# A change to a kernel

A Trainium2 kernel in Tile. Each change is traced through the code before it is run; then its result is given, and at the end why.

## The inputs

From the reference program:

~~~python
D_MODEL = 1024
BATCH = 1
SEQ = 1024
DEPTH = 1
CTX_LEN = 256
GRID_W = 64
D_CONV = 1024
CONV_W = 3
N_HEADS = 8
DK = 64
DV = 128
D_MLSTM = N_HEADS * DV
D_FF = 4 * D_MODEL
CHUNK = 128
N_DIR = 2
N_BRANCH = 2
EPS = 1e-6
STATE_SPLITS = (N_HEADS * DK, D_MLSTM, N_DIR * N_HEADS, N_DIR * N_HEADS)
REST_SPLITS = (N_HEADS * DK, D_MLSTM, D_CONV, D_CONV, D_CONV, N_BRANCH * D_MODEL)
COL_SPLITS = STATE_SPLITS + REST_SPLITS
D_IN = sum(COL_SPLITS)
N_STATE_COLS = sum(STATE_SPLITS)
COL_OFFSETS = tuple(np.cumsum(COL_SPLITS)[:-1].tolist())
STATE_OFFSETS = tuple(np.cumsum(STATE_SPLITS)[:-1].tolist())
F_GATE_OFFSET = N_HEADS * DK + D_MLSTM + N_DIR * N_HEADS
kernel_name = "hybrid_conv_mlstm_prefix_dit"
_drawn_inputs = setup_inputs
def setup_inputs(seed: int = 0) -> dict:
    key = jax.random.key(seed)
    ks = jax.random.split(key, 20)
    def nrm(k, shape, s):
        return jax.random.normal(k, shape, jnp.float32) * s
    b_in = nrm(ks[7], (DEPTH, D_IN), 0.02)
    b_in = b_in.at[:, F_GATE_OFFSET:F_GATE_OFFSET + N_DIR * N_HEADS].add(
        jnp.tile(jnp.linspace(3.0, 6.0, N_HEADS), N_DIR))
    return {
        "x": nrm(ks[0], (BATCH, SEQ, D_MODEL), 1.0),
        "c": nrm(ks[1], (BATCH, D_MODEL), 1.0),
        "ctx": nrm(ks[2], (BATCH, CTX_LEN, D_MODEL), 1.0),
        "c_ctx": nrm(ks[3], (D_MODEL,), 1.0),
        "w_mod": nrm(ks[4], (DEPTH, D_MODEL, 6 * D_MODEL), 0.5 * D_MODEL ** -0.5),
        "b_mod": nrm(ks[5], (DEPTH, 6 * D_MODEL), 0.02),
        "norm1_w": 1.0 + nrm(ks[6], (DEPTH, D_MODEL), 0.02),
        "w_in": nrm(ks[8], (DEPTH, D_MODEL, D_IN), D_MODEL ** -0.5),
        "b_in": b_in,
        "conv_w": nrm(ks[9], (DEPTH, CONV_W, D_CONV), 0.5),
        "mlstm_norm_w": 1.0 + nrm(ks[10], (DEPTH, D_MLSTM), 0.02),
        "w_conv_out": nrm(ks[11], (DEPTH, D_CONV, D_MODEL), D_CONV ** -0.5),
        "w_mlstm_out": nrm(ks[12], (DEPTH, D_MLSTM, D_MODEL), D_MLSTM ** -0.5),
        "w_out": nrm(ks[13], (DEPTH, D_MODEL, D_MODEL), D_MODEL ** -0.5),
        "norm2_w": 1.0 + nrm(ks[14], (DEPTH, D_MODEL), 0.02),
        "w_ff1": nrm(ks[15], (DEPTH, D_MODEL, D_FF), D_MODEL ** -0.5),
        "w_ff2": nrm(ks[16], (DEPTH, D_FF, D_MODEL), D_FF ** -0.5),
        "final_norm_w": 1.0 + nrm(ks[17], (D_MODEL,), 0.02),
    }
def setup_inputs(seed=0):
    import zlib
    import numpy as np
    out = dict(_drawn_inputs(seed))
    spreads = {}
    factors = {'ctx': 24.792,
     'c_ctx': 27.344,
     'norm1_w': 6.798,
     'mlstm_norm_w': 64.0,
     'norm2_w': 48.784,
     'final_norm_w': 8.045,
     'w_mlstm_out': 3.082}
    for name, (base, spread) in spreads.items():
        noise = np.random.default_rng([zlib.crc32(name.encode()), seed]).standard_normal(out[name].shape)
        drawn = base * np.exp(spread * noise) if base else spread * noise
        out[name] = __import__('jax').numpy.asarray(drawn.astype(out[name].dtype))
    for name, factor in factors.items():
        out[name] = (out[name] * factor).astype(out[name].dtype)
    return out
~~~

## The kernel

This version passes the check below. Parts that the changes do not touch are left out, as marked.

~~~python
from contextlib import ExitStack
import concourse.bass as bass
import concourse.tile as tile
from concourse import mybir
from concourse._compat import with_exitstack
F32 = mybir.dt.float32
F32R = mybir.dt.float32r
AF = mybir.ActivationFunctionType
ALU = mybir.AluOpType
PSUM = bass.MemoryType.PSUM
P = 128
D = 1024
KT = 8
T = 1024
TT = 8
NCTX = 2
H = 8
NF = 32
EPS = 1e-6
NPG = 37
NPG2 = 4
PUMP = 1000.0
F32N = (11, 13, 15)
MOD_RATE = 0.16
U_K, U_Q, U_O, U_X, U_GC, U_GB, U_MA, U_MB = 0, 4, 8, 16, 24, 32, 40, 48
NUNIT = 56
COLS = {}
_off = 0
for _name, _n in (("unit_b", NUNIT), ("n1", 8), ("n2", 8), ("mn", 8), ("cw", 24), ("bmod", 48), ("c2", 16)):
    COLS[_name] = (_off, _n)
    _off += _n
NCOL = _off
CST = {}
_off = 0
for _name, _n in (("ident", 128), ("mask", 256), ("ones", 128), ("ident2", 128), ("flip", 128), ("dsel", 128), ("t2", 64), ("tri", 256), ("e", 8), ("sel", 16), ("selt", 128), ("selc", 16), ("selct", 32), ("ec", 2), ("comb", 2)):
    if _name == "ident2":
        NCST0 = _off
    CST[_name] = (_off, _n)
    _off += _n
NCST = _off
@with_exitstack
def tile_block(ctx: ExitStack, tc: tile.TileContext, x, cx, w_mod, w_v0, w_v, w_unit, w_conv, w_mls, w_o, w_f1, w_f2, cols_d, rows_d, cst_d, out):
    nc = tc.nc
    V, A, G, PE, SY = nc.vector, nc.scalar, nc.gpsimd, nc.tensor, nc.sync
    cpool = ctx.enter_context(tc.tile_pool(name="cpool", bufs=1))
    dpool = ctx.enter_context(tc.tile_pool(name="dpool", bufs=1, space=bass.MemoryType.DRAM))
    pg = ctx.enter_context(tc.tile_pool(name="pg", bufs=NPG))
    ws = ctx.enter_context(tc.tile_pool(name="ws", bufs=2))
    def dma(dst, src, pin=True):
        i = SY.dma_start(dst, src)
        if pin:
            tc.keep_in_program_order(i)
    uid = [0]
    def nm(s):
        uid[0] += 1
        return f"{s}_{uid[0]}"
    def page(shape, dt=F32, name="pg"):
        return pg.tile(shape, dt, tag="pg", name=nm(name))
    def half(name):
        return ws.tile([P, 512], F32, tag="half", name=nm(name), bufs=4)
    cols = cpool.tile([P, NCOL], F32, name="cols")
    cst0 = cpool.tile([P, NCST0], F32, name="cst0")
    cst1 = page([P, NCST - NCST0], name="cst1")
    def col(name, i=0, n=1):
        o = COLS[name][0] + i
        return cols[:, o : o + n]
    def C(name):
        o, n = CST[name]
        if o < NCST0:
            return cst0[:, o : o + n]
        return cst1[:, o - NCST0 : o - NCST0 + n]
    ident, flip = C("ident"), C("flip")
    mask = C("mask").rearrange("p (d t) -> p d t", d=2)
    def split(src, hi, lo, eng_hi=None, eng_lo=None, pin=False):
        a = V.tensor_copy(hi, src) if eng_hi is V else A.activation(hi, src, AF.Copy)
        if pin:
            tc.keep_in_program_order(a)
        b = (eng_lo or G).tensor_tensor(lo, src, hi.bitcast(F32), op=ALU.subtract)
        if pin:
            tc.keep_in_program_order(b)
    def load_w_now(src, eng_lo=None, eng_hi=None):
        n = 1024
        st = ws.tile([P, n], F32, tag="wst", name=nm("wst"))
        dma(st, src, pin=False)
        hi = ws.tile([P, n], F32R, tag="whi", name=nm("whi"))
        lo = ws.tile([P, n], F32R, tag="wlo", name=nm("wlo"))
        split(st, hi, lo, eng_hi, eng_lo)
        return hi, lo
    stream, ready = [], []
    def fetch(n=1):
        while stream and len(ready) < n:
            ready.append(load_w_now(*stream.pop(0)))
    def take():
        fetch(1)
        w = ready.pop(0)
        fetch(1)
        return w
    pumps = []
    credit = [0.0]
    def pump_one():
        while pumps:
            try:
                next(pumps[0])
                return
            except StopIteration:
                pumps.pop(0)
    def pump(ns):
        credit[0] += ns
        while credit[0] >= PUMP:
            credit[0] -= PUMP
            pump_one()
    def drain():
        while pumps:
            pump_one()
    dma(cols, cols_d)
    ps_es = ExitStack()
    wm = ps_es.enter_context(tc.tile_pool(name="wm", bufs=2))
    psg = ps_es.enter_context(tc.tile_pool(name="psg", bufs=3, space=PSUM))
    psm = ps_es.enter_context(tc.tile_pool(name="psm", bufs=1, space=PSUM))
    def bank(tag="g"):
        if tag == "g":
            return psg.tile([P, 512], F32, tag="g", name=nm("psg"))
        return psm.tile([P, 512], F32, tag=tag, name=nm("ps" + tag), bufs=2 if tag == "o" else 1)
    sig = cpool.tile([P, 16], F32, name="sig")
    A.activation(sig, col("c2", 0, 16), AF.Sigmoid)
    sil = cpool.tile([P, 8, 2], F32, name="sil")
    V.tensor_tensor(sil, col("c2", 0, 16).rearrange("p (v k) -> p k v", v=2), sig.rearrange("p (v k) -> p k v", v=2), op=ALU.mult)
    silr = cpool.tile([P, 8, 4], F32R, name="silr")
    V.tensor_copy(silr[:, :, 0:2], sil)
    V.tensor_tensor(silr[:, :, 2:4], sil, silr[:, :, 0:2].bitcast(F32), op=ALU.subtract)
    sil4 = cpool.tile([P, 8, 4], F32, name="sil4")
    V.memset(sil4, 0.0)
    V.tensor_copy(sil4[:, :, 0:2], sil)
    eps_c = cpool.tile([P, 1], F32, name="eps_c")
    V.memset(eps_c, EPS)
    xs = {}
    def load_x(t, src):
        xt = page([P, D], name="x")
        dma(xt, src)
        return xt
    def wide(st, eng_hi=None, eng_lo=None):
        hi, lo = page([P, 1024], F32R, "whi"), page([P, 1024], F32R, "wlo")
        split(st, hi, lo, eng_hi, eng_lo, pin=True)
        return hi, lo
    def load_wide(src, **kw):
        st = page([P, 1024], name="wst")
        dma(st, src)
        return wide(st, **kw)
    def load_wide_s(src, **kw):
        st = ws.tile([P, 1024], F32, tag="wst", name=nm("wst"))
        dma(st, src)
        return wide(st, **kw)
    dma(cst0, cst_d[:, :NCST0])
    def rstd_of(xt, scratch):
        ss = ws.tile([P, 1], F32, tag="ss", name=nm("ss"))
        A.activation(scratch, xt, AF.Square, accum_out=ss)
        sd = ws.tile([P, 1], F32, tag="sd", name=nm("sd"))
        A.activation(sd, ss, AF.Sqrt, bias=eps_c, scale=1.0 / D)
        rs = ws.tile([P, 1], F32, tag="rs", name=nm("rs"))
        V.reciprocal(rs, sd)
        return rs
    xT = [page([P, 2, 512], name="xT") for _ in range(4)]
    def hat(t):
        xh = page([P, D], name="xh")
        rs = rstd_of(xs[t], xh)
        V.tensor_scalar(xh, xs[t], rs, None, op0=ALU.mult)
        xs[t] = xh
    def features(tiles, ks, put):
        for k in ks:
            b = bank(("m0", "m1")[k % 2])
            for j, t in enumerate(tiles):
                PE.transpose(b[:, j * P : (j + 1) * P], xs[t][:, k * P : (k + 1) * P], ident)
            put(k, b[:, : len(tiles) * P])
    comb = ws.tile([4, 2], F32, tag="comb", name="comb", bufs=1)
    dma(comb, cst_d[0:4, CST["comb"][0] : CST["comb"][0] + 2])
    mcol = bank("u")
    for n in range(16):
        st, k = divmod(n, KT)
        if k == 0:
            mrow = [bank("o" if st == 0 else "g") for _ in range(2)]
        src = w_mod[k * P : (k + 1) * P, st * D : (st + 1) * D]
        w = page([P, D], name="wmod")
        dma(w, src)
        if n in F32N:
            ops = [(sil4[:, k, :], w)]
        else:
            hi, lo = [ws.tile([P, D], F32R, tag=t_, name=nm(t_)) for t_ in ("whi", "wlo")]
            split(w, hi, lo, eng_lo=V, pin=True)
            ops = [(silr[:, k, :], hi), (silr[:, k, :], lo)]
        for hf in range(2):
            for i, (a, b) in enumerate(ops):
                PE.matmul(mrow[hf][0:4, :], a, b[:, hf * 512 : hf * 512 + 512], start=k == 0 and i == 0, stop=k == KT - 1 and i == len(ops) - 1)
        if n < 4:
            xs[n] = load_x(n, x[n * P : (n + 1) * P, :])
            hat(n)
        if 5 <= n < 13:
            features(range(0, 4), [n - 5], lambda k, b: A.copy(xT[k // 2][:, k % 2, :], b))
        if n == 10:
            wk0 = load_wide_s(w_unit[U_K], eng_lo=V)
        if n == 13:
            wq0 = load_wide_s(w_unit[U_Q], eng_lo=V)
        if k == KT - 1:
            for hf in range(2):
                r = half("mrow")[0:4, :]
                (A.copy if hf else V.tensor_copy)(r, mrow[hf][0:4, :])
                for i in range(4):
                    o = st * 16 + hf * 8 + i * 2
                    PE.matmul(mcol[:, o : o + 2], r[:, i * P : (i + 1) * P], comb, start=True, stop=True)
    for t in range(4, 8):
        xs[t] = load_x(t, x[t * P : (t + 1) * P, :])
    mcs = mcol[:, 0:32].rearrange("p (s k v) -> p v s k", s=2, v=2)
    mod1 = cpool.tile([P, 2, 2, 8], F32, name="mod1")
    for v in range(2):
        V.tensor_tensor(mod1[:, v], mcs[:, v], col("bmod", 0, 16).rearrange("p (s k) -> p s k", s=2), op=ALU.add)
        V.scalar_tensor_tensor(mod1[:, v, 1], mod1[:, v, 1], 1.0, col("n1", 0, 8), op0=ALU.add, op1=ALU.mult)
    hh_ = [page([P, T], F32R, "hh") for _ in range(KT)]
    hl_ = [page([P, T], F32R, "hl") for _ in range(KT)]
    def modulate_split(src, hi, lo, sh, sc, i, keep=None):
        n = src.free_size()
        tmp = keep if keep is not None else half("mtmp")[:, :n]
        V.tensor_scalar(tmp, src, sc, sh, op0=ALU.mult, op1=ALU.add)
        if hi is not None:
            A.activation(hi, tmp, AF.Copy)
            (G if i % 2 else V).tensor_tensor(lo, tmp, hi.bitcast(F32), op=ALU.subtract)
    def mod_x(k, src, g):
        sl = slice(g * 512, g * 512 + 512)
        modulate_split(src, hh_[k][:, sl], hl_[k][:, sl], mod1[:, 0, 0, k : k + 1], mod1[:, 0, 1, k : k + 1], k)
    for k in range(KT):
        mod_x(k, xT[k // 2][:, k % 2, :], 0)
    hch = [page([P, 1024], F32R, "hch") for _ in range(2)]
    hcl = [page([P, 1024], F32R, "hcl") for _ in range(2)]
    def cs_(k):
        return slice((k % 4) * 256, (k % 4) * 256 + 256)
    PASS = ((0, 0), (0, 1), (1, 0))
    def gemm_unit(w, act, rate=1.0):
        o = [bank(), bank()]
        for hf in range(2):
            for k in range(KT):
                for i, (a, b) in enumerate(PASS):
                    PE.matmul(o[hf], w[a][:, k * P : (k + 1) * P], act[b][k][:, hf * 512 : hf * 512 + 512], start=k == 0 and i == 0, stop=k == KT - 1 and i == 2)
                pump(650 * rate)
        return o
    hT = (hh_, hl_)
    def gemm_half(w, act, hf, o):
        for k in range(KT):
            for i, (a, b) in enumerate(PASS):
                for w_, o_ in zip(w, o):
                    PE.matmul(o_, w_[a][:, k * P : (k + 1) * P], act[b][k][:, hf * 512 : hf * 512 + 512], start=k == 0 and i == 0, stop=k == KT - 1 and i == 2)
    kb8 = cpool.tile([P, 4], F32, name="kb8")
    V.tensor_scalar(kb8, col("unit_b", U_K, 4), 0.125, None, op0=ALU.mult)
    def evac_k(p, kT, o, hf):
        A.activation(kT[:, hf * 512 : hf * 512 + 512], o, AF.Identity, bias=kb8[:, p : p + 1], scale=0.125)
    def evac_q(p, q2, o, hf):
        for hh in range(2):
            for dd in range(2):
                A.activation(
                    q2[hf][dd * 64 : dd * 64 + 64, hh, :], o[hh * 64 : hh * 64 + 64, :],
                    AF.Identity, bias=col("unit_b", U_Q + p)[hh * 64 : hh * 64 + 64, :],
                )
    for p in range(1, 4):
        stream += [(w_v[p - 1, :, 0:1024],), (w_v[p - 1, :, 1024:2048], V), (w_unit[U_K + p],), (w_unit[U_Q + p],)]
    stream += [(w_unit[U_O + h],) for h in range(H)]
    for n in range(KT):
        stream += [(w_unit[U_MB + n],), (w_mls[n],)]
    for j in range(KT):
        stream += [(w_unit[U_X + j],), (w_unit[U_GC + j],), (w_unit[U_GB + j],)]
    for n in range(KT):
        stream += [(w_unit[U_MA + n],), (w_conv[n],)]
    for _ in range(2):
        stream += [(w_o[hf, q], V if q % 2 else G) for hf in range(2) for q in range(4)]
    stream += [(w_f1[f],) for f in range(2, NF)]
    gb = wm.tile([P, 32], F32, name="gb", bufs=1)
    dma(gb, rows_d[0:1, 1024:1056].to_broadcast([P, 32]))
    gz = wm.tile([P, 2, 160], F32, tag="e", name="gz")
    def begin_v(p):
        n = 288 if p == 0 else 256
        kper = 3 if p == 0 else 4
        vb = wm.tile([P, 256], F32, tag="vb", name=nm("vb"), bufs=1)
        dma(vb, rows_d[0:1, p * 256 : p * 256 + 256].to_broadcast([P, 256]), pin=p == 0)
        wts = {}
        for i0 in range(0, KT, kper):
            kn = min(kper, KT - i0)
            if p == 0:
                st = ws.tile([P, 1024], F32, tag="wst", name=nm("v0s"))[:, : kper * n].rearrange("p (k n) -> p k n", n=n)
                dma(st[:, :kn, :], w_v0[:, i0 : i0 + kn, :])
                hi, lo = [ws.tile([P, kper, n], F32R, tag=t_, name=nm(t_)) if i0 < 2 * kper else page([P, kper, n], F32R, t_) for t_ in ("whi", "wlo")]
                split(st[:, :kn, :], hi[:, :kn, :], lo[:, :kn, :], eng_lo=V, pin=True)
            else:
                if i0 == 0:
                    fetch(2)
                hi, lo = ready.pop(0)
                hi = hi.rearrange("p (k n) -> p k n", n=256)
                lo = lo.rearrange("p (k n) -> p k n", n=256)
            for k in range(kn):
                wts[i0 + k] = (hi[:, k, :], lo[:, k, :])
        va = [page([P, 2, 4, 129], name="va") for _ in range(2)]
        vc = wm.tile([P, 2, 2, 129], F32, tag="vc", name=nm("vc"), bufs=1)
        for t_ in va:
            tc.keep_in_program_order(G.memset(t_[:, :, :, 128:129], 1.0))
        G.memset(vc[:, :, :, 128:129], 1.0)
        return va, vc, vb, wts, n
    def chunk_v(p, c, vs):
        va, vc, vb, wts, n = vs
        o = bank()
        for k in range(KT):
            if c < 8:
                acts = [hT[i][k][:, c * P : (c + 1) * P] for i in range(2)]
            else:
                cc = (k % 4) * 256 + (c - 8) * P
                acts = [(hch, hcl)[i][k // 4][:, cc : cc + P] for i in range(2)]
            for i, (a, b) in enumerate(((0, 0), (0, 1), (1, 0))):
                PE.matmul(o[:, :n], acts[a], wts[k][b], start=k == 0 and i == 0, stop=k == KT - 1 and i == 2)
            if k % 4 == 3:
                pump(1300)
        dst = va[c // 4][:, :, c % 4, 0:128] if c < 8 else vc[:, :, c - 8, 0:128]
        V.tensor_tensor(dst, o[:, 0:256].rearrange("p (h v) -> p h v", h=2), vb.rearrange("p (h v) -> p h v", h=2), op=ALU.add)
        if p == 0:
            for i in range(2):
                gd_ = (gz[:, i, 0:128].rearrange("p (d c h) -> p d c h", d=2, c=8)[:, :, c] if c < 8 else gz[:, i, 128:160].rearrange("p (d c h) -> p d c h", d=2, c=2)[:, :, c - 8])
                s_ = slice(i * 16, i * 16 + 16)
                V.tensor_tensor(gd_, o[:, 256 + i * 16 : 272 + i * 16].rearrange("p (d h) -> p d h", d=2), gb[:, s_].rearrange("p (d h) -> p d h", d=2), op=ALU.add)
    def proj_v(p):
        vs = begin_v(p)
        for c in (8, 9, 0, 1, 2, 3, 4, 5, 6, 7):
            chunk_v(p, c, vs)
            if c == 5:
                fetch(1)
        return vs[:2]
    def proj_k(p):
        w = take() if p else wk0
        kT = page([P, T], name="kT") if p else kT0
        if p:
            o = gemm_unit(w, hT)
            for hf in range(2):
                evac_k(p, kT, o[hf], hf)
        kcT = wm.tile([P, 256], F32, tag="kcT", name=nm("kcT"), bufs=1)
        o = bank()
        for k in range(KT):
            for i, (a, b) in enumerate(PASS):
                PE.matmul(o[:, :256], w[a][:, k * P : (k + 1) * P], (hch, hcl)[b][k // 4][:, cs_(k)], start=k == 0 and i == 0, stop=k == KT - 1 and i == 2)
        pump(2600)
        A.activation(kcT, o[:, :256], AF.Identity, bias=kb8[:, p : p + 1], scale=0.125)
        return kT, kcT
    def proj_q(p):
        q2 = [page([P, 2, 512], name="q2") for _ in range(2)]
        o = gemm_unit(take(), hT)
        for hf in range(2):
            evac_q(p, q2, o[hf], hf)
        return q2
    gt = {n_: cpool.tile([P, 160 if n_ == "a" else 128], F32, name="gt_" + n_) for n_ in ("a", "wk", "gd")}
    ga = gt["a"]
    gv = {n_: t_[:, 0:128].rearrange("p (d c h) -> p d c h", d=2, c=8) for n_, t_ in gt.items()}
    wkc = cpool.tile([P, 2, 2, 8], F32, name="wkc")
    md = cpool.tile([P, 8, 8], F32, name="md")
    hsT = [None] * H
    nmd = dpool.tile([2, P, P], F32, name="nmd")
    nmv = nmd.rearrange("i (d c h) t -> i d c h t", d=2, c=8)
    def gates():
        IF = cst1[:, 0:256]
# ... lines 360 to 363 left out
        def small(n):
            i = next(i for i in range(3) if used[i] + n <= 1024)
            used[i] += n
            return sm[i][:, used[i] - n : used[i]]
        gi, f = gz[:, 0], gz[:, 1]
        u, v, r, rc, lf = [small(160) for _ in range(5)]
        A.activation(u, f, AF.Abs)
        A.activation(u, u, AF.Exp, scale=-1.0)
        V.tensor_scalar(v, u, 1.0, None, op0=ALU.add)
        V.tensor_scalar(r, v, -1.0, None, op0=ALU.add)
        V.tensor_tensor(r, u, r, op=ALU.subtract)
        V.reciprocal(rc, v)
        V.tensor_tensor(r, r, rc, op=ALU.mult)
        A.activation(v, v, AF.Ln)
        V.tensor_tensor(r, r, v, op=ALU.add)
        V.scalar_tensor_tensor(lf, f, 0.0, r, op0=ALU.min, op1=ALU.subtract)
        yield
        o = bank("u")
        for d in range(2):
            PE.matmul(o[:, d * 64 : d * 64 + 64], tri[:, d], lf[:, d * 64 : d * 64 + 64], start=True, stop=True)
            b0 = 128 + d * 16
            PE.matmul(o[:, b0 : b0 + 16], tri[:, d], lf[:, b0 : b0 + 16], start=True, stop=False)
            here, there = (8, 0) if d == 0 else (0, 8)
            PE.matmul(o[:, b0 + here : b0 + here + 8], ones, lf[:, b0 + there : b0 + there + 8], start=False, stop=True)
        o2 = bank("m0")
        PE.matmul(o2[:, 0:2], lf[:, 0:128], ones[:, 0:2], start=True, stop=True)
        PE.matmul(o2[0:32, 2:4], lf[:, 128:160], ones[:, 0:2], start=True, stop=True)
        V.tensor_tensor(ga, gi, o[:, 0:160], op=ALU.subtract)
        bt = small(128)
        V.tensor_copy(bt, o[:, 0:128])
        bl = small(1)
        V.tensor_copy(bl, o2[:, 0:1])
        ec = small(3)
        V.tensor_copy(ec[0:32, 2:3], o2[0:32, 2:3])
        yield
        o = bank("m1")
        PE.matmul(o[:, 0:256], ga[:, 0:128], IF, start=True, stop=True)
        PE.matmul(o[0:32, 256:384], ga[:, 128:160], ident, start=True, stop=True)
        mx, cm = small(1), small(1)
        V.tensor_reduce(mx, o[:, 0:128], axis=mybir.AxisListType.X, op=ALU.max)
        V.tensor_reduce(cm[0:32], o[0:32, 256:384], axis=mybir.AxisListType.X, op=ALU.max)
        eb = small(16)
        V.tensor_scalar(eb[:, 0:8], E, mx, None, op0=ALU.mult)
        V.tensor_scalar(eb[:, 8:16], E, bl, None, op0=ALU.mult)
        V.tensor_scalar(ec[0:32, 0:2], C("ec")[0:32], cm[0:32], None, op0=ALU.mult)
        at = small(128)
        for d in range(2):
            rows = slice(d * 64, d * 64 + 64)
            ar = o[rows, d * 128 : d * 128 + 128]
            V.tensor_copy(at[rows], ar)
            V.tensor_tensor_scan(at[rows], at[rows], at[rows], -3.0e38, op0=ALU.max, op1=ALU.max)
        yield
        o = bank("u")
        PE.matmul(o[0:16, 0:16], C("sel"), eb, start=True, stop=True)
        PE.matmul(o[0:16, 16:19], C("selc")[0:32], ec[0:32], start=True, stop=True)
        al = small(19)
        V.tensor_copy(al[0:16], o[0:16, 0:19])
        m0, nmul, mp, dg = small(1), small(1), small(9), small(32)
        V.tensor_reduce(m0[0:16], al[0:16, 16:18], axis=mybir.AxisListType.X, op=ALU.max)
        V.tensor_scalar(nmul[0:16], m0[0:16], 0.0, -1.0, op0=ALU.max, op1=ALU.mult)
        V.scalar_tensor_tensor(mp[0:16, 0:1], m0[0:16], 0.0, al[0:16, 18:19], op0=ALU.max, op1=ALU.add)
        V.tensor_tensor_scan(mp[0:16, 1:9], al[0:16, 0:8], al[0:16, 8:16], mp[0:16, 0:1], op0=ALU.max, op1=ALU.add)
        V.tensor_scalar(dg[0:16], C("selct")[0:16], nmul[0:16], None, op0=ALU.mult)
        yield
        o = bank("m0")
        PE.matmul(o[:, 0:8], C("selt")[0:16], mp[0:16, 0:8], start=True, stop=True)
        PE.matmul(o[:, 8:40], ones[0:16], dg[0:16], start=True, stop=True)
        sel, mpr, ne, dec = small(8), small(1), small(1), small(1)
        V.tensor_tensor(sel, o[:, 0:8], E, op=ALU.mult)
        V.tensor_reduce(mpr, sel, axis=mybir.AxisListType.X, op=ALU.add)
        q, dg2 = small(128), small(128)
        V.tensor_scalar(q, at, mpr, -1.0, op0=ALU.max, op1=ALU.mult)
        V.tensor_scalar(ne, mx, mpr, -1.0, op0=ALU.max, op1=ALU.mult)
        V.tensor_scalar(dg2, ident, ne, None, op0=ALU.mult)
        A.activation(dec, mpr, AF.Exp, bias=ne)
        wk_ = wkc.rearrange("p d c h -> p (d c h)")
        V.tensor_tensor(wk_, ga[:, 128:160], o[:, 8:40], op=ALU.add)
        A.activation(wk_, wk_, AF.Exp)
        yield
        o = bank("m1")
        PE.transpose(o[:, 128:256], q, ident)
        PE.matmul(o[:, 0:128], ones, dg2, start=True, stop=True)
        ts, td, nmr = small(128), small(64), small(256).rearrange("p (i t) -> p i t", i=2)
        V.tensor_copy(ts, o[:, 128:256])
        V.tensor_scalar(td, C("t2"), dec, None, op0=ALU.mult)
        V.tensor_tensor(gt["wk"], ga[:, 0:128], o[:, 0:128], op=ALU.add)
        A.activation(gt["wk"], gt["wk"], AF.Exp)
        gd = gt["gd"]
        V.tensor_tensor(gd[:, 0:64], ts[:, 0:64], bt[:, 0:64], op=ALU.subtract)
        V.tensor_copy(nmr[0:64, 0], q[0:64])
        yield
        o = bank("u")
        PE.matmul(o[:, 0:128], ts, flip, start=True, stop=True)
        PE.matmul(o[:, 128:192], flip, ts[:, 64:128], start=True, stop=True)
        PE.matmul(o[:, 192:256], C("dsel"), td, start=True, stop=True)
        V.tensor_copy(nmr[64:128, 0], o[64:128, 0:128])
        A.activation(nmr[:, 1], nmr[:, 0], AF.Exp, bias=mpr)
        dma(nmd.rearrange("i r t -> r i t"), nmr, pin=False)
        V.tensor_copy(md.rearrange("p c h -> p (c h)"), o[:, 192:256])
        V.tensor_tensor(gd[:, 64:128], o[:, 128:192], bt[:, 64:128], op=ALU.subtract)
        A.activation(gd, gd, AF.Exp)
        yield
    wqz = [wm.tile([P, 2, 2, 128], F32, name=f"wqz{i}", bufs=1) for i in range(2)]
    for t_ in wqz:
        G.memset(t_, 0.0)
    def mlstm(p, va, vc, kT, kcT, q2):
        h0 = 2 * p
        cs = [page([P, 2, 4, 129], name="cs") for _ in range(2)]
        def C_(t, c):
            return t[c // 4][:, :, c % 4, :]
        def weighted_k(src, wk):
            kt_ = bank("u")
            PE.transpose(kt_[:, 0:128], src, ident)
            kw = wm.tile([P, 2, 2, 64], F32, tag="kw", name=nm("kw"))
            V.tensor_tensor(
                kw, kt_[:, 0:128].rearrange("p (h k) -> p h k", h=2)[:, :, None, :].to_broadcast([P, 2, 2, 64]),
                wk.rearrange("p d h -> p h d")[:, :, :, None].to_broadcast([P, 2, 2, 64]), op=ALU.mult)
            return kw.rearrange("p h d k -> p h (d k)")
        kwc = [weighted_k(kcT[:, c * P : (c + 1) * P], wkc[:, :, c, h0 : h0 + 2]) for c in range(2)]
        kw = weighted_k(kT[:, 0:P], gv["wk"][:, :, 0, h0 : h0 + 2])
        uo = bank("o")
        for hh in range(2):
            for c in range(2):
                PE.matmul(uo[:, hh * 129 : hh * 129 + 129], kwc[c][:, hh], vc[:, hh, c, :], start=c == 0, stop=c == 1)
        uv = uo[:, 0:258].rearrange("p (h v) -> p h v", h=2)
        V.tensor_copy(C_(cs, 0)[0:64], uv[0:64])
        V.tensor_copy(C_(cs, 7)[64:128], uv[64:128])
        yield
        us = [page([P, 2, 4, 129], name="us") for _ in range(2)]
        for c in range(8):
            kn = weighted_k(kT[:, (c + 1) * P : (c + 2) * P], gv["wk"][:, :, c + 1, h0 : h0 + 2]) if c < 7 else None
            uo = bank("o")
            for hh in range(2):
                PE.matmul(uo[:, hh * 129 : hh * 129 + 129], kw[:, hh], va[c // 4][:, hh, c % 4, :], start=True, stop=True)
            A.copy(C_(us, c), uo[:, 0:258].rearrange("p (h v) -> p h v", h=2))
            kw = kn
            yield
        def prep(c):
            e = wm.tile([P, 2, 2, 128], F32, tag="e", name=nm("e"))
            dma(e, nmv[0, :, c, h0 : h0 + 2, :].unsqueeze(0).to_broadcast([P, 2, 2, 128]), pin=False)
            w = wm.tile([P, 2, 128], F32, tag="w", name=nm("w"))
            for d in range(2):
                dma(w[d * 64 : d * 64 + 64], nmv[1, d : d + 1, c, h0 : h0 + 2, :].to_broadcast([64, 2, 128]), pin=False)
            for hh in range(2):
                for d in range(2):
                    V.scalar_tensor_tensor(e[:, d, hh], e[:, d, hh], gv["a"][:, d, c, h0 + hh : h0 + hh + 1], mask[:, d], op0=ALU.add, op1=ALU.min)
            A.activation(e, e, AF.Exp)
            wz = wqz[c % 2]
            for d in range(2):
                ds_ = slice(d * 64, d * 64 + 64)
                G.tensor_tensor(wz[ds_, :, d, :], w[ds_], q2[c // 4][ds_, :, (c % 4) * P : (c % 4) * P + P], op=ALU.mult)
            return e, wz
        def scores(c, e):
            sd = []
            for hh in range(2):
                lo_ = slice(hh * 64, hh * 64 + 64)
                mt = bank(("m0", "m1")[hh])
                PE.matmul(mt[:, 0:128], kT[lo_, c * P : (c + 1) * P], q2[c // 4][lo_, hh, (c % 4) * P : (c % 4) * P + P], start=True, stop=True)
                sdt = wm.tile([P, 2, 128], F32, tag="sdt", name=nm("sdt"), bufs=3)
                V.tensor_tensor(sdt, mt[:, None, 0:128].to_broadcast([P, 2, 128]), e[:, :, hh], op=ALU.mult)
                sd.append(sdt)
            return sd
        pr = [prep(0), prep(1)]
        for j in range(7):
            n = 7 - j
            for hh in range(2):
                h = h0 + hh
                V.scalar_tensor_tensor(C_(cs, j + 1)[0:64, hh], C_(cs, j)[0:64, hh], md[0:64, j, h : h + 1], C_(us, j)[0:64, hh], op0=ALU.mult, op1=ALU.add)
                V.scalar_tensor_tensor(C_(cs, n - 1)[64:128, hh], C_(cs, n)[64:128, hh], md[64:128, n, h : h + 1], C_(us, n)[64:128, hh], op0=ALU.mult, op1=ALU.add)
        yield
        sd = scores(0, pr[0][0])
        hs = [page([P, 8, 128], name="hs") for _ in range(2)]
        ssq = wm.tile([P, 2, 8], F32, tag="ssq", name=nm("ssq"), bufs=2)
        for c in range(8):
            wz = pr[c][1]
            yield
            ots = []
            for hh in range(2):
                ot = bank("o")
                for d in range(2):
                    os_ = ot[:, d * 129 : d * 129 + 129]
                    PE.matmul(os_, sd[hh][:, d], va[c // 4][:, hh, c % 4, :], start=True, stop=False)
                    PE.matmul(os_, wz[:, hh, d, :], C_(cs, c)[:, hh], start=False, stop=True)
                ots.append(ot)
            if c < 7:
                sd = scores(c + 1, pr[c + 1][0])
            if c < 6:
                pr.append(prep(c + 2))
            for hh in range(2):
                o2 = ots[hh][:, 0:258].rearrange("p (d v) -> p d v", d=2)
                dn = wm.tile([P, 2], F32, tag="dn", name=nm("dn"))
                A.activation(dn, o2[:, :, 128], AF.Abs)
                V.tensor_tensor(dn, dn, gv["gd"][:, :, c, h0 + hh], op=ALU.max)
                rcp = wm.tile([P, 2], F32, tag="rcp", name=nm("rcp"))
                V.reciprocal(rcp, dn)
                n0 = wm.tile([P, 128], F32, tag="n0", name=nm("n0"))
                A.activation(n0, o2[:, 0, 0:128], AF.Copy, scale=rcp[:, 0:1])
                V.scalar_tensor_tensor(hs[hh][:, c, :], o2[:, 1, 0:128], rcp[:, 1:2], n0, op0=ALU.mult, op1=ALU.add)
                A.activation(n0, hs[hh][:, c, :], AF.Square, accum_out=ssq[:, hh, c : c + 1])
            yield
        A.activation(ssq, ssq, AF.Sqrt, bias=eps_c, scale=1.0 / 128)
        V.reciprocal(ssq, ssq)
        for hh in range(2):
            h = h0 + hh
            hT_ = hs[hh].rearrange("p c v -> p (c v)")
            for c0 in range(0, 8, 4):
                for c in range(c0, c0 + 4):
                    G.tensor_scalar(hs[hh][:, c, :], hs[hh][:, c, :], ssq[:, hh, c : c + 1], None, op0=ALU.mult) if c % 2 else A.activation(hs[hh][:, c, :], hs[hh][:, c, :], AF.Copy, scale=ssq[:, hh, c : c + 1])
                yield
                b = bank("u")
                for c in range(c0, c0 + 4):
                    PE.transpose(b[:, (c - c0) * P : (c - c0 + 1) * P], hs[hh][:, c, :], ident)
                A.activation(hT_[:, c0 * P : c0 * P + 512], b, AF.Copy, scale=col("mn", h))
                if c0:
                    hsT[h] = hT_
    kT0 = page([P, T], name="kT")
    q20 = [page([P, 2, 512], name="q2") for _ in range(2)]
    vs0 = begin_v(0)
    dma(cst1, cst_d[:, NCST0:])
    for hf in range(2):
        if hf:
            for t in range(4, 8):
                hat(t)
            features(range(4, 8), range(KT), lambda k, b: mod_x(k, b, 1))
            for t in range(NCTX):
                xs[8 + t] = load_x(8 + t, cx[t * P : (t + 1) * P, :])
        o = [bank(), bank()]
        gemm_half((wk0, wq0), hT, hf, o)
        evac_k(0, kT0, o[0], hf)
        evac_q(0, q20, o[1], hf)
        for c in range(4 * hf, 4 * hf + 4):
            chunk_v(0, c, vs0)
    for t in range(8, 10):
        hat(t)
    features(range(8, 10), range(KT), lambda k, b: modulate_split(b, hch[k // 4][:, cs_(k)], hcl[k // 4][:, cs_(k)], mod1[:, 1, 0, k : k + 1], mod1[:, 1, 1, k : k + 1], k))
    chunk_v(0, 8, vs0)
    chunk_v(0, 9, vs0)
    pumps.append(gates())
    kT, kcT = proj_k(0)
    pumps.append(mlstm(0, *vs0[:2], kT, kcT, q20))
    for p in range(1, 4):
        va, vc = proj_v(p)
        kT, kcT = proj_k(p)
        q2 = proj_q(p)
        pumps.append(mlstm(p, va, vc, kT, kcT, q2))
    def evac2(o, f):
        for hf in range(2):
            f(o[hf], slice(hf * 512, hf * 512 + 512))
    Bh, Bl = [], []
    def o_unit(h):
        o = gemm_unit(take(), hT)
        while hsT[h] is None:
            pump_one()
        hi, lo = page([P, T], F32R, "Bh"), page([P, T], F32R, "Bl")
        def f(b, s):
            sg = half("sg")
            A.activation(sg, b, AF.Sigmoid, bias=col("unit_b", U_O + h))
            V.tensor_tensor(sg, sg, hsT[h][:, s], op=ALU.mult)
            split(sg, hi[:, s], lo[:, s], eng_lo=V)
        evac2(o, f)
        Bh.append(hi)
# ... lines 625 to 628 left out
    B = (Bh, Bl)
    ps_es.close()
    psg = ctx.enter_context(tc.tile_pool(name="psg2", bufs=8, space=PSUM))
    pg2 = ctx.enter_context(tc.tile_pool(name="pg2", bufs=NPG2))
    def page2(shape, dt=F32, name="pg2"):
        return pg2.tile(shape, dt, tag="pg2", name=nm(name))
    def gated(mu, act, n, f, rate=0.0):
        om = gemm_unit(take(), hT, rate)
        sg = [half("sg") for _ in range(2)]
        for hf in range(2):
            A.activation(sg[hf], om[hf], AF.Sigmoid, bias=col("unit_b", mu + n))
        oy = gemm_unit(take(), act, rate)
        for hf in range(2):
            f(oy[hf], sg[hf], slice(hf * 512, hf * 512 + 512))
    m2 = cpool.tile([P, 4, 8], F32, name="m2")
    def mod_rest():
        for s in range(4):
            acc = page([P, D], name="macc")
            for k in range(KT):
                st = pg2.tile([P, D], F32, tag="mst", name=nm("mst"), bufs=1)
                dma(st, w_mod[k * P : (k + 1) * P, (s + 2) * D : (s + 3) * D], pin=False)
                if k == 0:
                    V.tensor_scalar(acc, st, sil[:, k, 0:1], None, op0=ALU.mult)
                else:
                    V.scalar_tensor_tensor(acc, st, sil[:, k, 0:1], acc, op0=ALU.mult, op1=ALU.add)
                yield
            yield
            yield
            b = bank()
            for k in range(KT):
                PE.matmul(b[:, 2 * k : 2 * k + 2], acc[:, k * P : (k + 1) * P], C("ones")[:, 0:2], start=True, stop=True)
            V.tensor_tensor(m2[:, s], b[:, 0:16].rearrange("p (k v) -> p k v", v=2)[:, :, 0], col("bmod", 16 + 8 * s, 8), op=ALU.add)
        V.scalar_tensor_tensor(m2[:, 2], m2[:, 2], 1.0, col("n2", 0, 8), op0=ALU.add, op1=ALU.mult)
    def grow(s):
        g = page([P, D], name="grow")
        for hf in range(2):
            b = bank()
            for k in range(4):
                PE.transpose(b[:, k * P : (k + 1) * P], m2[:, s, 4 * hf + k : 4 * hf + k + 1].to_broadcast([P, P]), ident)
            A.copy(g[:, hf * 512 : hf * 512 + 512], b)
        return g
    pumps.append(mod_rest())
    t2 = []
    for n in range(KT):
        t = page2([P, T], name="t2") if n < NPG2 else page([P, T], name="t2")
        gated(U_MB, B, n, lambda b, sg, s: V.tensor_tensor(t[:, s], b, sg, op=ALU.mult), MOD_RATE)
        t2.append(t)
    Ah, Al, Af = [], [], []
    def split_a():
        hi, lo = page([P, T], F32R, "Ah"), page([P, T], F32R, "Al")
        split(Af.pop(0), hi, lo)
        Ah.append(hi)
        Al.append(lo)
    for j in range(KT):
        o = gemm_unit(take(), hT, MOD_RATE)
        xin = page([P, T], name="xin")
        evac2(o, lambda b, s: A.activation(xin[:, s], b, AF.Identity, bias=col("unit_b", U_X + j)))
        o = gemm_unit(take(), hT, MOD_RATE)
        evac2(o, lambda b, s: V.scalar_tensor_tensor(xin[:, s], b, col("unit_b", U_GC + j), xin[:, s], op0=ALU.add, op1=ALU.mult))
        a = page([P, T], name="cva")
        V.tensor_scalar(a, xin, col("cw", 8 + j), None, op0=ALU.mult)
        av = a.rearrange("p (r t) -> p r t", t=64)
        uv = xin.rearrange("p (r t) -> p r t", t=64)
        V.scalar_tensor_tensor(av[:, :, 1:64], uv[:, :, 0:63], col("cw", j), av[:, :, 1:64], op0=ALU.mult, op1=ALU.add)
        V.scalar_tensor_tensor(av[:, :, 0:63], uv[:, :, 1:64], col("cw", 16 + j), av[:, :, 0:63], op0=ALU.mult, op1=ALU.add)
        o = gemm_unit(take(), hT, MOD_RATE)
        evac2(o, lambda b, s: V.scalar_tensor_tensor(a[:, s], b, col("unit_b", U_GB + j), a[:, s], op0=ALU.add, op1=ALU.mult))
        Af.append(a)
        if j < 4:
# ... lines 698 to 701 left out
    for n in range(KT):
        def f(b, sg, s):
            V.tensor_tensor(sg, b, sg, op=ALU.mult)
            G.tensor_tensor(t2[n][:, s], t2[n][:, s], sg, op=ALU.add)
        gated(U_MA, (Ah, Al), n, f)
    Mh, Ml = [], []
    for n in range(KT):
        hi, lo = page([P, T], F32R, "Mh"), page([P, T], F32R, "Ml")
        split(t2[n], hi, lo, eng_lo=V if n % 2 else G)
        Mh.append(hi)
        Ml.append(lo)
# ... lines 713 to 734 left out
    def norm2(tg):
        hats = []
        for t in range(4 * tg, 4 * tg + 4):
            xh = page([P, D], name="xh")
            rs = rstd_of(x1[t], xh)
            V.tensor_scalar(xh, x1[t], rs, None, op0=ALU.mult)
            hats.append(xh)
        return hats
    def h2_features(tg, hats):
        sl = slice(tg * 512, tg * 512 + 512)
        for k in range(KT):
            b = bank()
            for j, xh in enumerate(hats):
                PE.transpose(b[:, j * P : (j + 1) * P], xh[:, k * P : (k + 1) * P], ident)
            if tg == 0:
                modulate_split(b, None, None, m2[:, 1, k : k + 1], m2[:, 2, k : k + 1], k, keep=h2f[k // 2][:, k % 2, :])
            else:
                modulate_split(b, h2h[k][:, sl], h2l[k][:, sl], m2[:, 1, k : k + 1], m2[:, 2, k : k + 1], k)
    def load_x1(tg):
        for t in range(4 * tg, 4 * tg + 4):
            x1[t] = page2([P, D], name="x1") if t < NPG2 else page([P, D], name="x1")
            dma(x1[t], x[t * P : (t + 1) * P, :])
# ... lines 757 to 769 left out
    NB = 4
# ... lines 771 to 775 left out
        def relu2(f, b, hf):
            s = slice(hf * 512, hf * 512 + 512)
            r = half("relu")
            A.activation(r, b, AF.Relu)
            A.activation(r, r, AF.Square)
            split(r, fh[f][:, s], fl[f][:, s], eng_hi=V, eng_lo=V)
        def load_w2(f):
            w2.append(load_wide_s(w_f2[(blk * NB + f) * P : (blk * NB + f + 1) * P, :]))
# ... lines 784 to 824 left out
    def units(w):
        k, n = w.shape
        return np.ascontiguousarray(w.reshape(KT, P, n // P, P).transpose(2, 1, 0, 3).reshape(n // P, P, KT * P))
    def colv(v):
        return v.reshape(-1, P).T
# ... lines 830 to 862 left out
    def rows128(a):
        return np.concatenate([a, np.zeros((P - a.shape[0], a.shape[1]))], axis=0)
# ... lines 865 to 881 left out
def kernel(**inputs):
# ... lines 883 to 889 left out
    for name, a in _layout({k: _np.asarray(v) for k, v in inputs.items()}).items():
        arrays[f"in_{name}_dram"] = a
        args.append(nc.dram_tensor(f"in_{name}_dram", a.shape, _mybir.dt.from_np(a.dtype), kind="ExternalInput").ap())
    args.append(nc.dram_tensor("out_0_dram", (T, D), F32, kind="ExternalOutput").ap())
# ... lines 894 to 898 left out
~~~

## The check

Each version is built for the chip and then run in the instruction-level simulator with its race detector on. The run must end, and the outputs must be finite and agree with the reference within bounds. A version can fail by a data race, a semaphore race, a deadlock, NaN or inf, wrong values, a read of memory that it has not written, or a refusal by the build. The simulator fills memory that was never written with NaN and refuses most reads of bytes that still belong to an earlier tile. Tile gives a tile its slot at its first write; tiles of one tag take their slots in the order in which the code first writes them, while other ready work may be reordered; a deadlock over slots is found when the kernel is built.

## Change 1, to the kernel above

~~~diff
--- before.py
+++ after.py
@@ -20,7 +20,9 @@
 NPG = 37
 NPG2 = 4
 PUMP = 1000.0
-F32N = (11, 13, 15)
+F32N = (1, 3, 5, 7, 9, 11, 13, 15)
+XN = (13,)
+WKN = 14
 MOD_RATE = 0.16
 U_K, U_Q, U_O, U_X, U_GC, U_GB, U_MA, U_MB = 0, 4, 8, 16, 24, 32, 40, 48
 NUNIT = 56
@@ -133,6 +135,7 @@
     V.tensor_copy(sil4[:, :, 0:2], sil)
     eps_c = cpool.tile([P, 1], F32, name="eps_c")
     V.memset(eps_c, EPS)
+    A.activation(sig[:, 0:1], eps_c, AF.Sqrt)
     xs = {}
     def load_x(t, src):
         xt = page([P, D], name="x")
@@ -159,7 +162,6 @@
         rs = ws.tile([P, 1], F32, tag="rs", name=nm("rs"))
         V.reciprocal(rs, sd)
         return rs
-    xT = [page([P, 2, 512], name="xT") for _ in range(4)]
     def hat(t):
         xh = page([P, D], name="xh")
         rs = rstd_of(xs[t], xh)
@@ -167,7 +169,7 @@
         xs[t] = xh
     def features(tiles, ks, put):
         for k in ks:
-            b = bank(("m0", "m1")[k % 2])
+            b = bank(("m0", "o", "m1", "o")[k % 4])
             for j, t in enumerate(tiles):
                 PE.transpose(b[:, j * P : (j + 1) * P], xs[t][:, k * P : (k + 1) * P], ident)
             put(k, b[:, : len(tiles) * P])
@@ -190,15 +192,12 @@
         for hf in range(2):
             for i, (a, b) in enumerate(ops):
                 PE.matmul(mrow[hf][0:4, :], a, b[:, hf * 512 : hf * 512 + 512], start=k == 0 and i == 0, stop=k == KT - 1 and i == len(ops) - 1)
-        if n < 4:
-            xs[n] = load_x(n, x[n * P : (n + 1) * P, :])
-            hat(n)
-        if 5 <= n < 13:
-            features(range(0, 4), [n - 5], lambda k, b: A.copy(xT[k // 2][:, k % 2, :], b))
-        if n == 10:
+        if n in XN:
+            t = XN.index(n)
+            xs[t] = load_x(t, x[t * P : (t + 1) * P, :])
+            hat(t)
+        if n == WKN:
             wk0 = load_wide_s(w_unit[U_K], eng_lo=V)
-        if n == 13:
-            wq0 = load_wide_s(w_unit[U_Q], eng_lo=V)
         if k == KT - 1:
             for hf in range(2):
                 r = half("mrow")[0:4, :]
@@ -206,6 +205,10 @@
                 for i in range(4):
                     o = st * 16 + hf * 8 + i * 2
                     PE.matmul(mcol[:, o : o + 2], r[:, i * P : (i + 1) * P], comb, start=True, stop=True)
+    for t in range(len(XN), 4):
+        xs[t] = load_x(t, x[t * P : (t + 1) * P, :])
+        hat(t)
+    wq0 = load_wide_s(w_unit[U_Q], eng_lo=V)
     for t in range(4, 8):
         xs[t] = load_x(t, x[t * P : (t + 1) * P, :])
     mcs = mcol[:, 0:32].rearrange("p (s k v) -> p v s k", s=2, v=2)
@@ -218,15 +221,17 @@
     def modulate_split(src, hi, lo, sh, sc, i, keep=None):
         n = src.free_size()
         tmp = keep if keep is not None else half("mtmp")[:, :n]
-        V.tensor_scalar(tmp, src, sc, sh, op0=ALU.mult, op1=ALU.add)
+        if i % 2 and keep is None:
+            A.activation(tmp, src, AF.Identity, bias=sh, scale=sc)
+        else:
+            V.tensor_scalar(tmp, src, sc, sh, op0=ALU.mult, op1=ALU.add)
         if hi is not None:
             A.activation(hi, tmp, AF.Copy)
             (G if i % 2 else V).tensor_tensor(lo, tmp, hi.bitcast(F32), op=ALU.subtract)
     def mod_x(k, src, g):
         sl = slice(g * 512, g * 512 + 512)
         modulate_split(src, hh_[k][:, sl], hl_[k][:, sl], mod1[:, 0, 0, k : k + 1], mod1[:, 0, 1, k : k + 1], k)
-    for k in range(KT):
-        mod_x(k, xT[k // 2][:, k % 2, :], 0)
+    features(range(4), range(KT), lambda k, b: mod_x(k, b, 0))
     hch = [page([P, 1024], F32R, "hch") for _ in range(2)]
     hcl = [page([P, 1024], F32R, "hcl") for _ in range(2)]
     def cs_(k):
@@ -271,7 +276,7 @@
     stream += [(w_f1[f],) for f in range(2, NF)]
     gb = wm.tile([P, 32], F32, name="gb", bufs=1)
     dma(gb, rows_d[0:1, 1024:1056].to_broadcast([P, 32]))
-    gz = wm.tile([P, 2, 160], F32, tag="e", name="gz")
+    gz = wm.tile([P, 2, 160], F32, tag="e", name="gz", bufs=3)
     def begin_v(p):
         n = 288 if p == 0 else 256
         kper = 3 if p == 0 else 4
@@ -333,7 +338,7 @@
             o = gemm_unit(w, hT)
             for hf in range(2):
                 evac_k(p, kT, o[hf], hf)
-        kcT = wm.tile([P, 256], F32, tag="kcT", name=nm("kcT"), bufs=1)
+        kcT = half("kcT")[:, 0:256]
         o = bank()
         for k in range(KT):
             for i, (a, b) in enumerate(PASS):
@@ -499,7 +504,7 @@
             kw = kn
             yield
         def prep(c):
-            e = wm.tile([P, 2, 2, 128], F32, tag="e", name=nm("e"))
+            e = wm.tile([P, 2, 2, 128], F32, tag="e", name=nm("e"), bufs=3)
             dma(e, nmv[0, :, c, h0 : h0 + 2, :].unsqueeze(0).to_broadcast([P, 2, 2, 128]), pin=False)
             w = wm.tile([P, 2, 128], F32, tag="w", name=nm("w"))
             for d in range(2):
@@ -552,14 +557,15 @@
             for hh in range(2):
                 o2 = ots[hh][:, 0:258].rearrange("p (d v) -> p d v", d=2)
                 dn = wm.tile([P, 2], F32, tag="dn", name=nm("dn"))
-                A.activation(dn, o2[:, :, 128], AF.Abs)
-                V.tensor_tensor(dn, dn, gv["gd"][:, :, c, h0 + hh], op=ALU.max)
+                V.tensor_tensor(dn, o2[:, :, 128], gv["gd"][:, :, c, h0 + hh], op=ALU.max)
+                V.scalar_tensor_tensor(dn, o2[:, :, 128], -1.0, dn, op0=ALU.mult, op1=ALU.max)
                 rcp = wm.tile([P, 2], F32, tag="rcp", name=nm("rcp"))
                 V.reciprocal(rcp, dn)
-                n0 = wm.tile([P, 128], F32, tag="n0", name=nm("n0"))
-                A.activation(n0, o2[:, 0, 0:128], AF.Copy, scale=rcp[:, 0:1])
-                V.scalar_tensor_tensor(hs[hh][:, c, :], o2[:, 1, 0:128], rcp[:, 1:2], n0, op0=ALU.mult, op1=ALU.add)
-                A.activation(n0, hs[hh][:, c, :], AF.Square, accum_out=ssq[:, hh, c : c + 1])
+                hc = hs[hh][:, c, :]
+                A.activation(hc, o2[:, 0, 0:128], AF.Copy, scale=rcp[:, 0:1])
+                V.scalar_tensor_tensor(hc, o2[:, 1, 0:128], rcp[:, 1:2], hc, op0=ALU.mult, op1=ALU.add)
+                sq = wm.tile([P, 128], F32, tag="sq", name=nm("sq"), bufs=1)
+                A.activation(sq, hc, AF.Square, accum_out=ssq[:, hh, c : c + 1])
             yield
         A.activation(ssq, ssq, AF.Sqrt, bias=eps_c, scale=1.0 / 128)
         V.reciprocal(ssq, ssq)
@@ -588,7 +594,11 @@
             for t in range(NCTX):
                 xs[8 + t] = load_x(8 + t, cx[t * P : (t + 1) * P, :])
         o = [bank(), bank()]
-        gemm_half((wk0, wq0), hT, hf, o)
+        if hf == 0:
+            gemm_half((wk0,), hT, hf, o[:1])
+            gemm_half((wq0,), hT, hf, o[1:])
+        else:
+            gemm_half((wk0, wq0), hT, hf, o)
         evac_k(0, kT0, o[0], hf)
         evac_q(0, q20, o[1], hf)
         for c in range(4 * hf, 4 * hf + 4):
~~~

### Trace

1. The hunks in order.
 - `F32N` grows to every odd n; new `XN = (13,)` and `WKN = 14`.
 - A Sqrt activation writes `sig[:, 0:1]`.
 - The four `xT` pages are removed.
 - `features` rotates PSUM tags m0, o, m1, o.
 - x0, wk0 and wq0 loads and hats move inside or after the modulation loop.
 - `modulate_split` uses ScalarE for odd i, when there is no `keep`.
 - `mod_x` is fed straight from PSUM.
 - Tag "e" gets bufs=3 in both places.
 - `kcT` moves from wm to tag "half" (4 slots).
 - The denominator is computed by two VectorE operations.
 - `n0` is replaced by in-place `hc` plus `sq` with bufs=1.
 - The first half of the K/Q gemm is split into two calls.

2. Modulation rows. For n=0, k=0: `ops` has two pairs and start is true at i=0. For n=1 (now fp32) `ops = [(sil4[:, k, :], w)]`, start is false, and it accumulates. For n=7, k=7: `len(ops)` is 1, so stop is true at i=0. n=8 restarts on the two "g" banks; n=15 closes them. `silr` columns are hi,hi,lo,lo and `sil4` columns are sil,sil,0,0, so rows 0..3 keep the meaning that `comb` sums. The old set already mixed fp32 and fp32r matmuls in the st=1 group. Precision only rises.

3. `A.activation(sig[:, 0:1], eps_c, AF.Sqrt)`. Does anyone still need sig? Its only printed reader is the multiply that makes `sil`, traced earlier, and the write-after-read is tracked by Tile. `eps_c` is memset on the line before. sqrt(1e-6) is finite.

4. Who writes `xs[0..3]` before the first feature? n=13 has `XN.index(13)` = 0, so x0 is loaded and hatted. After the loop `range(len(XN), 4)` is 1, 2, 3. All four exist before `features(range(4), ...)`. wk0 comes at n=14, wq0 after the hats; both precede `gemm_half`. `mod1` is filled before `features` is called. `ident` lies in `cst0`, whose DMA is earlier. No name is read unset.

5. PSUM. psg has 3 banks, psm has u, m0, m1 and two o: 8 in all, unchanged. For k=0..3 features take m0, o, m1, o. The st=0 `mrow` held both o banks, but they were copied out at n=7. `mcol` holds u until `mod1`, and features never ask for u. In the hf=1 and ctx calls, no mlstm is active yet (`pumps` is empty), so o is free. Each bank is read by one `put` operation, then released. Transposes into one bank and its reader are ordered by tracking.

6. Page slots, 37. Is there a point where program order needs a slot freed later? During the loop only wmod pages rotate, plus x0/xh0 and wk0 (2). At the first features: xh0-3 (4), x4-7 (4), wk0 and wq0 (4), hh and hl (16): 28. Afterwards xh0-3 go: 24. `begin_v(0)` adds hi/lo for i0=6 (2) and va (2), cst1 (1), kT0 (1), q20[0] (1): 31. `hat(4)` adds one and then x4 leaves: 32. After those features, with q20[1], 28, plus x8, x9 (2), hch/hcl (4) and one transient: 35. The old version carried xT in place of xh0-3, so the peak does not rise. Pinned instructions follow the same program order, so no cycle forms.

7. The ws tags. Even n take one whi and one wlo each, then their matmuls free them; odd n take none. load_wide_s takes wst and writes into pages. `begin_v(0)` takes two whi and two wlo, kept until `chunk_v(0, 9)`; nothing else asks for ws whi/wlo until `proj_k(0)` has passed. In printed order `take()` is skipped for p=0, and the first `fetch` is in `begin_v(1)`. This closes.

8. `kcT = half("kcT")[:, 0:256]`. Could it starve the four half slots? The reader is the first piece of `mlstm(p)`. Each kcT is read in program order before the next is written, and the pump schedule is not altered. So about one kcT is alive. Between `proj_k(0)` and `o_unit` no printed code but `proj_k` requests a half. In `o_unit` one sg is in use per evacuation, with kcT(3) perhaps alive: at most three. `while hsT[h] is None: pump_one()` precedes the sg requests. Lines of gates are partly left out; its `small` slices 1024-wide tiles, which a 512-wide half could not be. The written range, columns 0..255, covers both transposes.

9. `modulate_split` odd branch: `A.activation(tmp, src, AF.Identity, bias=sh, scale=sc)` gives sc*src+sh, the same as mult then add. sh and sc are [P,1] fp32 SBUF columns; src is fp32 PSUM, readable by ScalarE. GpSimd then reads only tmp and hi in SBUF. With `keep` the VectorE form remains. Then `hi` is a ScalarE Copy of tmp; both halves of hh and hl are still written by g=0 and g=1.

10. SBUF space must be added up, because a third e was added.
 - pg: largest page 1032*4 = 4128, times 37 = 152736.
 - ws: 4*2048 + 6*4096 + ss/sd/rs 192 + comb 32 = 32992.
 - cpool: cols 672, cst0 2048, sig 64, sil 64, silr 128, sil4 128, eps 32, mod1 128, kb8 32, gt 1664, wkc 128, md 256, m2 128 = 5472.
 - wm after: gb 128, e 6144, vb 1024, vc 2080, kw 2048, wqz 4096, w 2048, sdt 3072, ssq 128, dn 64, rcp 64, sq 512 = 21408.
 - Total 212608. The Trainium skill's SBUF page leaves about 208 KiB, about 212,800 bytes, after the descriptor scratch: about 200 bytes spare.

 Before, wm was 20896: +2048 for e, -1024 kcT, -1024 n0, +512 sq. Without moving kcT and shrinking n0 it would not fit; with both it does. Unseen cpool tiles could eat the spare bytes, but the printed sum fits. After `ps_es.close()`, pg2 needs 4*4096 + 4096 = 20480, under the wm region's size.

11. Tag "e" consistency. Both `gz` and `prep` pass bufs=3, so no disagreement arises. gz holds one slot until gates' ga; mlstm(0) starts only after gates ends, as `pumps[0]` is exhausted first. prep(0), prep(1), prep(2) take slots; `wqz[c % 2]` still has two buffers: prep(c+2) is traced after the matmuls of c that read the same wz, and tracking orders them.

12. Denominator. First dn = max(o, gd); then (o * -1) max dn = max(-o, o, gd) = max(|o|, gd). Each instruction has one PSUM input, as the PSUM page requires. Shapes are [P,2] for `o2[:, :, 128]` and `gv["gd"][:, :, c, h]`. The second writes dn over its own input at equal addresses, element for element.

13. `hc` in place. ScalarE writes rcp0*o2[0]; VectorE computes o2[1]*rcp1 + hc into hc; ScalarE squares hc into `sq`. Reads follow writes, with cross-engine waits from Tile. fp32 has no 2x_1P mode and a two-input operation has no 2-port mode, so exact in-place overlap keeps order. `sq` is never read; bufs=1 only serialises. hs keeps all eight c columns written for each hh.

14. Gemm split: `zip((wk0,), o[:1])` and `zip((wq0,), o[1:])` each run 24 matmuls into their own bank, with start at k=0, i=0 and stop at k=7, i=2. Different banks mean no zero-region conflict. evac_k and evac_q read the same banks as before.

15. Weighing. No step yields a certain fault. The riskiest points are the small SBUF margin, closed by the sum in step 10, and kcT in the half ring, closed by its four slots against at most three users. The riskiest new access is the in-place `hc`, closed by equal access patterns and tracked order. The forecast is a pass, with a build refusal over space as the remaining doubt.

Verdict before the run: it passes the check (chance of passing: 84 in 100).

### Result

The version passed the check.

## Why change 1 passed

A near version was refused by the build:

~~~text
AssertionError: scalar_tensor_tensor: in0 and in1 cannot both be in PSUM; an instruction reads at most one non-scalar input from PSUM (copy one to SBUF first)
  line 314, in chunk_v: pump(1300)
  line 111, in pump: pump_one()
  line 103, in pump_one: next(pumps[0])
  line 555, in mlstm: V.scalar_tensor_tensor(dn, o2[:, :, 128], -1.0, o2[:, :, 128], op0=ALU.mult, op1=ALU.max)
~~~

From that version to this one (the hunks that bear on the fault; 9 others are left out):

~~~diff
--- before.py
+++ after.py
@@ -553,6 +558,6 @@
                 o2 = ots[hh][:, 0:258].rearrange("p (d v) -> p d v", d=2)
                 dn = wm.tile([P, 2], F32, tag="dn", name=nm("dn"))
-                V.scalar_tensor_tensor(dn, o2[:, :, 128], -1.0, o2[:, :, 128], op0=ALU.mult, op1=ALU.max)
-                V.tensor_tensor(dn, dn, gv["gd"][:, :, c, h0 + hh], op=ALU.max)
+                V.tensor_tensor(dn, o2[:, :, 128], gv["gd"][:, :, c, h0 + hh], op=ALU.max)
+                V.scalar_tensor_tensor(dn, o2[:, :, 128], -1.0, dn, op0=ALU.mult, op1=ALU.max)
                 rcp = wm.tile([P, 2], F32, tag="rcp", name=nm("rcp"))
                 V.reciprocal(rcp, dn)
~~~

The version holds because each new denominator instruction reads the PSUM bank once. `V.tensor_tensor(dn, o2[:, :, 128], gv["gd"][:, :, c, h0 + hh], op=ALU.max)` pairs a PSUM input with an SBUF one. `V.scalar_tensor_tensor(dn, o2[:, :, 128], -1.0, dn, op0=ALU.mult, op1=ALU.max)` then takes `dn`, in SBUF, as its second input. The result is max(-o, o, gd), equal to the old max(|o|, gd).

The near version wrote `V.scalar_tensor_tensor(dn, o2[:, :, 128], -1.0, o2[:, :, 128], ...)`, where both tensor inputs are the bank of `ots[hh]`. The builder stopped there: "in0 and in1 cannot both be in PSUM". The deciding rule is stated by that message and by the Trainium skill's PSUM page: a VectorE instruction takes at most one tensor input from PSUM, and on trn2 a second one is read as zeros with no error. By that page, negative o would still give |o|, but positive o would give 0 before the max with `gd`; this is not run.

The other places hold by count: printed SBUF tiles sum to 212608 of about 212,800 bytes, and `features` draws on m0, m1 and two "o" banks that the modulation rows have already left. Those two counts come from the code, and the near version's run does not test them.

The trace in hindsight. The forecast was right. Step 12 decided it: it counted one PSUM input per instruction and derived max(-o, o, gd). Step 6's 35 pages is false. In program order `wq0` is last read by the hf=1 `gemm_half`, and the hat transient is gone before `hch` and `hcl` are written, so that point holds 32, as many as at `hat(4)`, and the conclusion against 37 slots stands. The recount gives 24 matmuls per call in step 14 and about 200 spare bytes in step 10. The pass settles the doubt over space from unseen tiles, and the doubt over half slots for `kcT`. Step 2 rested on `comb`, whose contents come from the left-out `_layout`; steps 8 and 11 rested on `gates`, which is partly left out.

To carry over. When a ScalarE absolute value of a PSUM column is replaced by VectorE arithmetic, count the tensor inputs of each new instruction that lie in PSUM, because using the same PSUM slice as both inputs counts as two. Ordering the maxima so that each takes the PSUM slice beside an input in SBUF keeps each instruction at one.
